# A change to a kernel

A Trainium2 kernel in Tile. Each change is traced through the code before it is run; then its result is given, and at the end why.

## The inputs

From the reference program:

~~~python
D_MODEL = 1024
BATCH = 1
SEQ = 256
DEPTH = 2
N_BRANCH = 4
BRANCH_W = 256
GM_GROUPS = 4
GM_CHUNK = 128
GM_GD = BRANCH_W // GM_GROUPS
POOL_WINDOWS = (2, 4, 8, 16)
POOL_GD = BRANCH_W // len(POOL_WINDOWS)
ATT_HEADS = 4
ATT_HD = BRANCH_W // ATT_HEADS
IDX_HEADS = 4
IDX_HD = 32
TOPK_MAX = 256
Q_BLOCK = 128
REL_BUCKETS = 32
REL_MAX_DIST = 128
CONV_K = 31
D_FF = 2816
EPS = 1e-6
IN_SIZES = (2 * BRANCH_W, BRANCH_W, BRANCH_W, BRANCH_W, BRANCH_W, IDX_HEADS * IDX_HD, IDX_HD, IDX_HEADS, 2 * BRANCH_W, N_BRANCH * D_MODEL)
IN_COLS = 2 * BRANCH_W + 4 * BRANCH_W + IDX_HEADS * IDX_HD + IDX_HD + IDX_HEADS + 2 * BRANCH_W + N_BRANCH * D_MODEL
HEAD_DIM = 64
ROPE_DIM = HEAD_DIM // 4
ROPE_THETA = 500000.0
NEG_INF = -1e30
RMS_EPS = 1e-6
NSA_HEADS = 4
NSA_CMP_LEN = 32
NSA_CMP_STRIDE = 16
NSA_CMP_HIDDEN = 128
NSA_SEL_LEN = 64
NSA_SEL_TOPK = 16
NSA_WINDOW = 512
NSA_FORCE_SCORE = 1e4
DIL_PATTERNS = ((128, 1), (512, 4), (2048, 16))
DIL_HEADS_PER_GROUP = 2
def setup_inputs(seed=0):
    out = dict(first_inputs(seed))
    for name, value in second_inputs(seed + 1).items():
        if name != "x":
            out[name + "_2"] = value
    return out
def setup_inputs(seed=0):
    import zlib
    import numpy as np
    out = dict(_drawn_inputs(seed))
    spreads = {}
    factors = {'gm_v_g': 3.156,
     'conv_b': 2.726,
     'conv_ln_b': 4.887,
     'ada_b_2': 5.201,
     'norm_g_2': 6.042,
     'nsa_cmp_pe_2': 8.0,
     'nsa_cmp_w1_2': 2.702,
     'fox_f_bias_2': 3.029}
    for name, (base, spread) in spreads.items():
        noise = np.random.default_rng([zlib.crc32(name.encode()), seed]).standard_normal(out[name].shape)
        drawn = base * np.exp(spread * noise) if base else spread * noise
        out[name] = jnp.asarray(drawn.astype(out[name].dtype))
    for name, factor in factors.items():
        out[name] = (out[name] * factor).astype(out[name].dtype)
    return out
~~~

## The kernel

This version passes the check below. Parts that the changes do not touch are left out, as marked.

~~~python
import math
from contextlib import ExitStack
import numpy as np
import concourse.bass as bass
import concourse.tile as tile
from concourse import mybir
from concourse._compat import with_exitstack
from concourse.bass_isa import ReduceOp
F32 = mybir.dt.float32
F32R = mybir.dt.float32r
BF = mybir.dt.bfloat16
AF = mybir.ActivationFunctionType
ALU = mybir.AluOpType
AX = mybir.AxisListType
PSUM = bass.MemoryType.PSUM
S = 256
D = 1024
DFF = 2816
NCH = DFF // 256
RAW_K = 2
RAW_BUFS = 4
HL_BUFS = 7
MAIN_BUFS = 12
SIDE_BUFS = {"at": 6, "gm": 3, "bt0": 2, "bt1": 2, "bt2": 2, "bt3": 2}
SKEW = 3
TAIL = 2
EARLY = 2
HELD = range(4, 6)
ADA_FROM, ADA_TO = 1, 8
CONST_AT = 2
GATES_FIRST = 2
POOL_TAPS = 19
LOW = 200
POOL_W = (2, 4, 8, 16)
BUCKET_START = list(range(16)) + [16, 19, 21, 24, 27, 31, 35, 40, 46, 52, 59, 67, 77, 87, 99, 113]
DILATED = ((128, 1), (512, 4), (2048, 16))
ROPE_FREQ = (1.0, 0.1939227432012558, 0.03760603070259094, 0.007292664609849453, 0.0014142135623842478,
             0.00027424818836152554, 5.3182957344688475e-05, 1.0313385246263351e-05)
NEG = -1e30
CAP = -1e38
TAKEN = -3e38
def tok(t):
    return slice(t * 128, (t + 1) * 128)
class Net:
    def __init__(self, tc, ctx, I):
        self.tc, self.nc, self.I = tc, tc.nc, I
        E = ctx.enter_context
        self.const = E(tc.tile_pool(name="const", bufs=1))
        self.wp = E(tc.tile_pool(name="wp", bufs=1))
        self.ap = E(tc.tile_pool(name="ap", bufs=1))
        self.sm = E(tc.tile_pool(name="sm", bufs=4))
        self.bp = None
        self.dram = E(tc.tile_pool(name="dram", bufs=1, space=bass.MemoryType.DRAM))
        self.mods = {}
        self.loads, self.last_norm, self.bg = 0, [], None
        self.ps = E(tc.tile_pool(name="ps", bufs=1, space=PSUM))
        nc = self.nc
        self.ident = self.const.tile([128, 128], F32, name="ident")
        nc.sync.dma_start(self.ident, I["c_ident"])
        self.mhalf = self.const.tile([128, 1], F32, name="mhalf")
        nc.vector.memset(self.mhalf, -0.5)
    def main(self, dt=F32, shape=(128, 512)):
        return self.ap.tile(list(shape), dt, name="main", bufs=MAIN_BUFS)
    def side(self, tag, dt=F32, shape=(128, 512)):
        return self.ap.tile(list(shape), dt, name=tag, bufs=SIDE_BUFS[tag])
    def mm(self, shape=(128, 512)):
        return self.ps.tile(list(shape), F32, name="mm", bufs=2)
    def tp(self, shape=(128, 4, 128)):
        return self.ps.tile(list(shape), F32, name="tp", bufs=2)
    def bank(self, shape=(128, 512)):
        return self.ps.tile(list(shape), F32, name="acc", bufs=4)
    def small(self, n, name, bufs=4):
        return self.sm.tile([128, n], F32, name=name, bufs=bufs)
    def bcast(self, name, off, n, out):
        a = self.I[name]
        self.nc.sync.dma_start(out, bass.AP(tensor=a.tensor, offset=a.offset + off, ap=[[0, 128], [1, n]]))
    def gain(self, name, row, tag):
        r = []
        for i in range(2):
            g = self.ap.tile([128, 512], F32, name=tag, bufs=2)
            self.bcast(name, row * D + i * 512, 512, g)
            r.append(g)
        return r
    def split(self, h, l, src):
        self.last_copy = self.nc.scalar.copy(h, src)
        self.last_split = self.nc.vector.tensor_tensor(l, src, h.bitcast(F32), op=ALU.subtract)
        return self.last_split
    def wload(self, src, n, width=512, early=0):
        nc = self.nc
        out = []
        for j in range(0, n, RAW_K):
            m = min(RAW_K, n - j)
            raw = self.wp.tile([128, RAW_K * 512], F32, name="raw", bufs=RAW_BUFS)
            nc.sync.dma_start(raw[:, :m * width], src[:, j * width:(j + m) * width])
            with ExitStack() as order:
# ... lines 96 to 100 left out
                        h, l = self.main(F32R), self.main(F32R)
                        self.split(h[:, :width], l[:, :width], raw[:, i * width:(i + 1) * width])
                        out.append((h[:, :width], l[:, :width]))
                else:
                    h = self.wp.tile([128, 1024], F32R, name="wh", bufs=HL_BUFS)
                    l = self.wp.tile([128, 1024], F32R, name="wl", bufs=HL_BUFS)
                    self.split(h[:, :m * width], l[:, :m * width], raw[:, :m * width])
                    out += [(h[:, i * width:(i + 1) * width], l[:, i * width:(i + 1) * width]) for i in range(m)]
            self.loads += 1
        return out
    def mm3(self, outs, xh, xl, ws, start, stop):
        nc = self.nc
        for o, (h, l) in zip(outs, ws):
            nc.tensor.matmul(o, xh, h, start=start, stop=False)
            nc.tensor.matmul(o, xh, l, start=False, stop=False)
        for o, (h, l) in zip(outs, ws):
            self.last_mm = nc.tensor.matmul(o, xl, h, start=False, stop=stop)
    def rstd(self, src, scale, eps=1e-6):
        nc = self.nc
        ss = self.small(2, "ss")
        for i, s in enumerate(src):
            junk = self.ap.tile([128, 512], BF, name="junk", bufs=1)
            nc.scalar.activation(junk[:, :s.shape[1]], s, AF.Square, scale=scale, accum_out=ss[:, i:i + 1])
        ms = self.small(1, "ms")
        if len(src) == 2:
            nc.vector.scalar_tensor_tensor(ms, ss[:, 0:1], eps, ss[:, 1:2], op0=ALU.add, op1=ALU.add)
        else:
            nc.vector.tensor_scalar(ms, ss[:, 0:1], eps, None, op0=ALU.add)
        return self.power(ms)
    def power(self, ms):
        r = self.small(1, "rs", 8)
        self.nc.gpsimd.tensor_tensor(r, ms, self.mhalf, op=ALU.pow)
        return r
    def transp(self, src, n, h, l):
        p = self.tp()
        for q in range(n):
            self.nc.tensor.transpose(p[:, q], src[:, q * 128:(q + 1) * 128], self.ident)
        self.split(h, l, p[:, :n])
    def newxT(self):
        return (self.ap.tile([128, 8, S], F32R, name="xTh", bufs=1),
                self.ap.tile([128, 8, S], F32R, name="xTl", bufs=1))
    def update1(self, t, acc, gpost, scale, eps):
        nc = self.nc
        us = []
        r = self.rstd(acc[t], scale, eps)
        for i, z in enumerate(acc[t]):
            u = self.side("bt3")
            nc.vector.tensor_tensor(u, z, gpost[i], op=ALU.mult)
            us.append(u)
        for u, x in zip(us, self.xs(t)):
            nc.vector.scalar_tensor_tensor(x, u, r, x, op0=ALU.mult, op1=ALU.add)
    def update2(self, t, acc, ga):
        nc = self.nc
        for i, x in enumerate(self.xs(t)):
            z = acc[t][i]
            nc.vector.tensor_tensor(z, z, ga[i], op=ALU.mult)
            nc.vector.tensor_tensor(x, x, z, op=ALU.add)
    def xs(self, t):
        return [self.x[t][:, i * 512:(i + 1) * 512] for i in range(2)]
    def put(self, y, xT, t, i):
        s = (slice(None), slice(4 * i, 4 * i + 4), tok(t))
        self.transp(y, 4, xT[0][s], xT[1][s])
    def norm1(self, t, xT, g):
        for i, x in enumerate(self.xs(t)):
            y = self.side("bt3")
            self.nc.vector.tensor_tensor(y, x, g[i], op=ALU.mult)
            self.put(y, xT, t, i)
        return self.rstd(self.xs(t), 1 / 32)
    def norm2(self, t, xT, g, sh):
        nc = self.nc
        ys = []
        for i, x in enumerate(self.xs(t)):
            y = self.side("bt3")
            nc.vector.tensor_tensor(y, x, g[i], op=ALU.mult)
            ys.append(y)
        r = self.rstd(self.xs(t), 1 / 32)
        for i, y in enumerate(ys):
            nc.vector.scalar_tensor_tensor(y, y, r, sh[i], op0=ALU.mult, op1=ALU.add)
            self.put(y, xT, t, i)
    def ffn(self, xT, rn, wgu, wdn):
        nc = self.nc
        xTh, xTl = xT
        acc = [[self.bank() for _ in range(2)] for t in range(2)]
        H, W, HC = {}, {}, {}
        def gu(c):
            w = self.wload(wgu[:, c * 4096:(c + 1) * 4096], 8, early=0 if c else EARLY)
            HC[c] = []
            pss = [self.mm() for _ in range(2)]
            steps = [(t, q) for t in range(2) for q in range(8)]
            for t, q in steps if c == 0 else sorted(steps, key=lambda s: s[1]):
                self.mm3([pss[t]], xTh[:, q, tok(t)], xTl[:, q, tok(t)], [w[q]], q == 0, q == 7)
            for t in range(2):
                ps = pss[t]
                g = self.side("at", F32, (128, 256))
                hc = self.side("gm", F32, (128, 256))
                if rn is None:
                    nc.scalar.activation(g, ps[:, :256], AF.Silu)
                    self.pace = nc.vector.tensor_tensor(hc, ps[:, 256:], g, op=ALU.mult)
                else:
                    nc.scalar.activation(g, ps[:, :256], AF.Silu, scale=rn[t])
                    self.pace = nc.vector.scalar_tensor_tensor(hc, ps[:, 256:], rn[t], g,
                                                               op0=ALU.mult, op1=ALU.mult)
                HC[c].append(hc)
                self.step(c)
        def tr(c):
            hh, hl = [self.side(f"bt{c % 4}", F32R, (128, 2, 2, 128)) for _ in range(2)]
            p = self.tp((128, 2, 2, 128))
            for t in range(2):
                for f in range(2):
                    nc.tensor.transpose(p[:, f, t], HC[c][t][:, f * 128:(f + 1) * 128], self.ident)
            self.pace = self.split(hh, hl, p)
            H[c] = (hh, hl)
            self.step(c)
        def dl(c):
            ww = self.wload(wdn[:, c * 2048:(c + 1) * 2048], 4)
            self.pace = self.last_split
            self.step(c + 1)
            W[c] = [(ww[2 * q], ww[2 * q + 1]) for q in range(2)]
        def dn(c, t, cols=slice(0, 2)):
            for q in range(2):
                self.mm3(acc[t][cols], H[c][0][:, q, t], H[c][1][:, q, t], W[c][q][cols],
                         c == 0 and q == 0, c == NCH - 1 and q == 1)
        first = NCH - SKEW
        for c in range(NCH):
            gu(c)
            if c == CONST_AT:
                self.soon()
            if c and c - 1 < first:
                dl(c - 1)
                dn(c - 1, 0)
# ... lines 231 to 239 left out
        self.acc = acc
# ... lines 241 to 247 left out
    def consts1(self):
        nc, I = self.nc, self.I
        self.rb = [self.bp.tile([128, 4, 128], F32, name=f"rb{j}") for j in range(2)]
        for j in range(2):
            nc.sync.dma_start(self.rb[j], I["c_relb"][:, j])
        self.tri = self.bp.tile([128, 128], F32, name="tri")
# ... lines 254 to 256 left out
        self.inv = self.bp.tile([128, 2, 16], F32, name="inv")
        nc.sync.dma_start(self.inv, I["c_inv"])
        self.pwbd = self.bp.tile([128, 2, 128], F32, name="pwbd")
        nc.vector.memset(self.pwbd, 0.0)
    def mix1(self, xT, rn, l):
        nc, I = self.nc, self.I
        xTh, xTl = xT
        sub = lambda nm: I[f"{nm}{l}"]
        pv = self.bp.tile([128, 2, 35], F32, name="pv", bufs=1)
        nc.sync.dma_start(pv, sub("m1_pv"))
        ws = self.ap.tile([128, 4, 128], F32, name="SH", bufs=2)
        nc.sync.dma_start(ws, sub("m1_ws"))
        wb = self.bp.tile([128, 4], F32, name="wb", bufs=1)
        nc.sync.dma_start(wb, sub("m1_wb"))
        gvg = self.bp.tile([128, 256], F32, name="gvg", bufs=1)
# ... lines 272 to 278 left out
        lnh = self.bp.tile([128, 2, 2], F32, name="lnh", bufs=1)
# ... lines 280 to 290 left out
        v = self.ap.tile([128, 2, 256], F32, name="SH", bufs=2)
        wi = self.bp.tile([128, 2, 4], F32, name="wi", bufs=1)
# ... lines 293 to 309 left out
        rb = self.bp.tile([128, S], F32, name="rbc", bufs=1)
# ... lines 311 to 327 left out
        ps = next(c0)
        qi = self.bp.tile([128, S], F32, name="qi", bufs=1)
        nc.vector.tensor_tensor(qi, ps[:, 0], rb, op=ALU.mult)
        kbd = [self.side("at", F32, (128, 2, S)) for _ in range(2)]
        for h in range(4):
            q = slice(32 * h, 32 * h + 32)
            if h % 2 == 0:
                nc.gpsimd.memset(kbd[h // 2], 0.0)
            nc.vector.tensor_tensor(kbd[h // 2][q, h % 2], ps[q, 1], rb[q], op=ALU.mult)
        ps = next(c0)
        qT = self.main(F32, (128, 2, S))
        nc.vector.tensor_tensor(qT, ps, rb2, op=ALU.mult)
        c1 = tchunk(1)
        ps = next(c1)
        kT = self.main(F32, (128, 2, S))
        nc.vector.tensor_tensor(kT, ps, rb2, op=ALU.mult)
        hT = self.bp.tile([128, 2, 30 + S], F32, name="cv", bufs=1)
        nc.gpsimd.memset(hT[:, :, :30], 0.0)
        ps = next(c1)
        gt = self.main(F32, (128, 2, S))
        nc.vector.tensor_tensor(gt, ps, rb2, op=ALU.mult)
        nc.scalar.activation(gt, gt, AF.Tanh, scale=0.5)
        c2 = tchunk(2)
        ps = next(c2)
        a = self.main(F32, (128, 2, S))
        nc.vector.scalar_tensor_tensor(a, ps, 0.5, rb2, op0=ALU.mult, op1=ALU.mult)
        nc.vector.scalar_tensor_tensor(hT[:, :, 30:], gt, 1.0, a, op0=ALU.add, op1=ALU.mult)
        ps = next(c2)
        pz = self.main(F32, (128, 2, S))
        nc.vector.tensor_tensor(pz, ps, rb2, op=ALU.mult)
        sel = []
        for t in range(2):
            ns = 128 * (t + 1)
            sc = self.bp.tile([128, S], F32, name="sc", bufs=2)
            rel = []
            for g in range(2):
                pb = self.bank((128, 2, S))
                nc.tensor.matmul(pb[:, :, :ns], qi[:, tok(t)], kbd[g][:, :, :ns],
                                 start=True, stop=True)
                a = self.side("at", F32, (128, 2, S))
                nc.scalar.activation(a[:, :, :ns], pb[:, :, :ns], AF.Relu, scale=32 ** -0.5)
                rel.append(a)
            nc.vector.tensor_scalar(sc[:, :ns], rel[0][:, 0, :ns], wi[:, t, 0:1], 0.0, op0=ALU.mult, op1=ALU.add)
# ... lines 371 to 380 left out
        for t in range(2):
            ns = 128 * (t + 1)
            po = self.bank((128, 2, 128))
            den, mx = self.small(4, "den"), self.small(4, "mx")
            for r in range(2):
                pb = self.bank((128, 2, S))
                for j in range(2):
                    nc.tensor.matmul(pb[:, j, :ns], qT[64 * r:64 * r + 64, j, tok(t)],
                                     kT[64 * r:64 * r + 64, j, :ns], start=True, stop=True)
                lg = self.side("at", F32, (128, 2, S))
                for j in range(2):
                    for u in range(t + 1):
# ... lines 393 to 406 left out
                for j in range(2):
                    for u in range(t + 1):
                        nc.tensor.transpose(p[:, 2 * u + j], lg[:, j, tok(u)], self.ident)
                pT = self.side("at", F32, (128, 2, 2, 128))
                nc.scalar.copy(pT[:, :t + 1], p[:, :2 * t + 2].rearrange("p (u j) n -> p u j n", j=2))
                for j in range(2):
                    for u in range(t + 1):
                        h = 2 * j + r
                        nc.tensor.matmul(po[64 * r:64 * r + 64, j], v[:, u, h * 64:(h + 1) * 64], pT[:, u, j],
                                         start=u == 0, stop=u == t)
            self.split(bT[2][0][:, :, tok(t)], bT[2][1][:, :, tok(t)], po)
        for t in range(2):
            z, sq = zs[t], self.side("gm")
            nc.scalar.activation(sq, z, AF.Square)
            nc.vector.tensor_scalar(sq, sq, 0.044715, 1.0, op0=ALU.mult, op1=ALU.add)
            nc.vector.tensor_tensor(sq, sq, z, op=ALU.mult)
            nc.scalar.activation(sq, sq, AF.Tanh, scale=math.sqrt(2.0 / math.pi))
            nc.vector.scalar_tensor_tensor(z, sq, 1.0, z, op0=ALU.add, op1=ALU.mult)
            r = self.rstd([z[:, 256:]], 1 / 16, 4e-6)
            nc.vector.scalar_tensor_tensor(sq[:, :256], z[:, 256:], r, gvg, op0=ALU.mult, op1=ALU.mult)
            pm = self.bank((128, 4, 64))
            for g in range(4):
                nc.tensor.matmul(pm[:, g], ws[:, g], sq[:, g * 64:(g + 1) * 64], start=True, stop=True)
            y = sq[:, 256:]
            nc.vector.tensor_tensor(y.rearrange("p (a b) -> p a b", a=4), pm,
                                    wb[:, :, None].to_broadcast([128, 4, 64]), op=ALU.add)
            nc.vector.scalar_tensor_tensor(y, y, 0.5, z[:, :256], op0=ALU.mult, op1=ALU.mult)
            self.transp(y, 2, bT[0][0][:, :, tok(t)], bT[0][1][:, :, tok(t)])
        e = 16 + S
        d = self.side("gm", F32, (128, 2, S))
        for c in range(2):
            P, s2, s4 = [self.bp.tile([128, e], F32, name=f"pl{j}", bufs=1) for j in range(3)]
            nc.gpsimd.memset(P[:, :16], 0.0)
            nc.gpsimd.tensor_copy(P[:, 16:], pz[:, c])
            nc.vector.tensor_tensor(s2[:, 1:], P[:, 1:], P[:, :e - 1], op=ALU.add)
            nc.vector.tensor_tensor(s4[:, 3:], s2[:, 3:], s2[:, 1:e - 2], op=ALU.add)
            if c:
                nc.vector.tensor_tensor(s2[:, 7:], s4[:, 7:], s4[:, 3:e - 4], op=ALU.add)
                nc.vector.tensor_tensor(s4[:, 15:], s2[:, 15:], s2[:, 7:e - 8], op=ALU.add)
            for k, (h, w) in enumerate(((slice(0, 64), s2), (slice(64, 128), s4))):
                nc.vector.tensor_tensor(d[h, c, :16], w[h, 16:32], self.inv[h, c], op=ALU.mult)
                nc.vector.scalar_tensor_tensor(d[h, c, 16:], w[h, 32:], 1.0 / POOL_W[2 * c + k], pz[h, c, 16:],
                                               op0=ALU.mult, op1=ALU.subtract)
        nc.vector.tensor_tensor(d[:, :, :16], d[:, :, :16], pz[:, :, :16], op=ALU.subtract)
        pb = self.bank((128, 2, S))
        for c in range(2):
            nc.tensor.matmul(pb[:, c], self.pwbd[:, c], d[:, c], start=True, stop=True)
        for c in range(2):
            nc.scalar.activation(bT[1][0][:, c], pb[:, c], AF.Identity, scale=pv[:, c, 32:33])
            nc.vector.scalar_tensor_tensor(bT[1][1][:, c], pb[:, c], pv[:, c, 32:33], bT[1][0][:, c].bitcast(F32),
                                           op0=ALU.mult, op1=ALU.subtract)
        low = self.tc.high_priority(offset=-LOW)
        low.__enter__()
        cv = self.bp.tile([128, 2, S], F32, name="cvt", bufs=1)
        for c in range(2):
            nc.vector.tensor_scalar(cv[:, c], hT[:, c, :S], pv[:, c, 0:1], pv[:, c, 31:32], op0=ALU.mult, op1=ALU.add)
            for j in range(1, 31):
                if c and j <= POOL_TAPS:
                    u = self.bp.tile([128, S], F32, name="tap", bufs=2)
                    nc.scalar.activation(u, hT[:, c, j:j + S], AF.Copy, scale=pv[:, c, j:j + 1])
                    nc.gpsimd.tensor_tensor(cv[:, c], cv[:, c], u, op=ALU.add)
                else:
                    nc.vector.scalar_tensor_tensor(cv[:, c], hT[:, c, j:j + S], pv[:, c, j:j + 1], cv[:, c],
                                                   op0=ALU.mult, op1=ALU.add)
        low.__exit__(None, None, None)
        p2 = self.tp((128, 2, S))
        for t in range(2):
            p = self.tp((128, 2, 128))
            for c in range(2):
                nc.tensor.transpose(p[:, c], cv[:, c, tok(t)], self.ident)
            st, mv = self.small(6, "bns"), self.small(2, "mv")
            pf = p.rearrange("p a b -> p (a b)")
            nc.vector.bn_stats(st, pf)
            nc.vector.bn_aggr(mv, st)
            ms = self.small(1, "ms")
            nc.vector.tensor_scalar(ms, mv[:, 1:2], 1e-6, None, op0=ALU.add)
            r = self.power(ms)
            n = self.side("gm")
            nc.vector.tensor_scalar(n[:, :256], pf, mv[:, 0:1], r, op0=ALU.subtract, op1=ALU.mult)
            for c in range(2):
                nc.tensor.transpose(p2[:, c, tok(t)], n[:, c * 128:(c + 1) * 128], self.ident)
        y, th = [self.side("gm", F32, (128, 2, S)) for _ in range(2)]
        for c in range(2):
            nc.scalar.activation(y[:, c], p2[:, c], AF.Identity, scale=pv[:, c, 33:34], bias=pv[:, c, 34:35])
            nc.scalar.activation(th[:, c], p2[:, c], AF.Tanh, scale=lnh[:, c, 0:1], bias=lnh[:, c, 1:2])
        nc.vector.scalar_tensor_tensor(y, th, 1.0, y, op0=ALU.add, op1=ALU.mult)
        nc.scalar.activation(bT[3][0], y, AF.Copy, scale=0.5)
        nc.vector.scalar_tensor_tensor(bT[3][1], y, 0.5, bT[3][0].bitcast(F32), op0=ALU.mult, op1=ALU.subtract)
        yield from finish(0)
    def merge(self, xT, rh, bT, wg, wbr, wo, order, nk):
# ... lines 497 to 499 left out
        G = {}
        def gates(u):
            i, n = divmod(u, nb)
            n = order[n]
            w = self.wload(wg[:, u * 4096:(u + 1) * 4096], 8)
            for t in range(2):
                ps = self.mm()
                for q in range(8):
                    self.mm3([ps], xTh[:, q, tok(t)], xTl[:, q, tok(t)], [w[q]], q == 0, q == 7)
                g = self.main()
                nc.scalar.activation(g, ps, AF.Tanh, scale=0.5 if rh is None else rh[t])
                G[i, n, t] = g
        yT = {}
        off = [0]
        def branches(i):
            y = [None, None]
            for n in order:
                w = self.wload(wbr[:, off[0] * 512:(off[0] + nk[n]) * 512], nk[n])
                off[0] += nk[n]
                for t in range(2):
# ... lines 520 to 525 left out
                    if y[t] is None:
                        y[t] = g
                    else:
                        nc.vector.tensor_tensor(y[t], y[t], g, op=ALU.add)
            for t in range(2):
# ... lines 531 to 533 left out
        def finish(done):
            for u in range(done, nb + GATES_FIRST):
                gates(u)
            branches(0)
            for u in range(nb + GATES_FIRST, 2 * nb):
                gates(u)
            branches(1)
            yield from last()
        def last():
            acc = [[self.bank() for _ in range(2)] for t in range(2)]
            w = self.wload(wo, 16)
            def out(q, t, cols=slice(0, 2)):
                h, l = yT[t, q // 4]
                self.mm3(acc[t][cols], h[:, q % 4], l[:, q % 4], w[2 * q:2 * q + 2][cols], q == 0, q == 7)
            self.acc = acc
            for t in range(2):
                for q in range(4):
# ... lines 551 to 561 left out
    def run(self, out):
        tc, nc, I = self.tc, self.nc, self.I
        self.x = [self.const.tile([128, D], F32, name=f"x{t}") for t in range(2)]
# ... lines 565 to 569 left out
        with tc.tile_pool(name="m1", bufs=1) as self.bp:
            steps = [(l, k) for l in range(2) for k in range(3)]
            for i, (l, k) in enumerate(steps):
                def soon(i=i, l=l, k=k):
                    if i == 0:
                        self.consts2()
                        self.consts1()
                    self.gpost = self.gain(("ffn1_post_g", "mix_post_g", "ffn2_post_g")[k], l, "GA")
                    if i < len(steps) - 1:
                        nl, nk = steps[i + 1]
                        self.g = self.gain(("ffn1_pre_g", "mix_pre_g", "ffn2_pre_g")[nk], nl, "G")
                self.soon = soon
                last = i == len(steps) - 1
                if k == 1:
                    gen = self.mix1(xT, rn, l)
                    upd = (1 / 32, 4e-6)
                else:
                    j = 1 + k // 2
                    gen = self.ffn(xT, rn, I[f"gu{l}{j}"], I[f"dn{l}{j}"])
                    upd = (1 / 16, 1e-6)
                nxT, rn = None, []
                for t in gen:
                    if t == 0:
                        if last:
                            vec = [self.mod(0, 0, 1, "G"), self.mod(0, 0, 0, "SH")]
                        nxT = self.newxT()
                    self.update1(t, self.acc, self.gpost, *upd)
                    if last:
                        self.norm2(t, nxT, *vec)
                    else:
                        rn.append(self.norm1(t, nxT, self.g))
                self.loads, self.last_norm = 0, [self.last_copy.ins, self.last_split.ins] if k else []
                xT = nxT
        with tc.tile_pool(name="m2", bufs=1) as self.bp:
            for i, (l, k) in enumerate(steps):
                def soon(i=i, l=l, k=k):
                    if i == 0:
                        self.mixconsts2()
                    self.ga = self.mod(l, k, 2, "GA")
                    if i == len(steps) - 1:
                        self.g = self.gain("final_norm_g_2", 0, "G")
                    else:
                        nl, nk = steps[i + 1]
                        self.vec = [self.mod(nl, nk, 1, "G"), self.mod(nl, nk, 0, "SH")]
                self.soon = soon
                last = i == len(steps) - 1
                if k == 1:
                    gen = self.mix2(xT, l)
                else:
                    gen = self.ffn(xT, None, I[f"gu2{l}{k // 2}"], I[f"dn2{l}{k // 2}"])
                nxT = None
                for t in gen:
                    self.update2(t, self.acc, self.ga)
                    if last:
                        ys = []
# ... lines 625 to 627 left out
                        r = self.rstd(self.xs(t), 1 / 32)
                        nc.scalar.activation(ys[0], ys[0], AF.Copy, scale=r)
                        nc.vector.tensor_scalar(ys[1], ys[1], r, None, op0=ALU.mult)
                        for h, y in enumerate(ys):
                            nc.sync.dma_start(out[0, tok(t), h * 512:(h + 1) * 512], y)
                    else:
                        nxT = nxT or self.newxT()
                        self.norm2(t, nxT, *self.vec)
                self.loads, self.last_norm = 0, [self.last_copy.ins, self.last_split.ins] if k else []
                xT = nxT
    def consts2(self):
        nc, I = self.nc, self.I
        c = self.const.tile([128, 8], F32, name="cin")
        nc.sync.dma_start(c, I["c_2"])
        self.cond = self.const.tile([128, 8], F32, name="cond")
        nc.scalar.activation(self.cond, c, AF.Silu)
        self.bg = self.ada()
    def ada(self):
        nc, I = self.nc, self.I
        wide = lambda tag, bufs, n=512: self.ap.tile([128, n], F32, name=tag, bufs=bufs)
        def row(name, off, out):
            a = I[name]
            nc.gpsimd.dma_start(out, bass.AP(tensor=a.tensor, offset=a.offset + off, ap=[[512, 1], [1, 512]]))
        jobs = [(l, j, v, i) for l in range(2) for j in range(3) for v in (1, 0, 2) for i in range(2)]
        part = [(job, k) for job in jobs for k in range(0, 8, 2)]
        col = lambda job: (3 * job[1] + job[2]) * D + job[3] * 512
        acc, g = {}, {}
        def load(job, k):
            l, j, v, i = job
            if k == 0:
                acc[job] = wide("adaa", 3)
                nc.gpsimd.memset(acc[job], 0.0)
                row("ada_b_2", l * 9 * D + col(job), acc[job][:1])
            if k == 6 and v == 1:
                g[job] = self.main()[:1]
                row("norm_g_2", (l * 3 + j) * D + i * 512, g[job])
            w = wide("adaw", 2, 1024)
            nc.sync.dma_start(w, I[f"ada{l}"][:, 8 * col(job) + k * 512:8 * col(job) + (k + 2) * 512])
            return w
        def finish(job, m):
            l, j, v, i = job
            with self.tc.issue_after(self.pace.ins):
                if v == 1:
                    nc.vector.scalar_tensor_tensor(m[:1], m[:1], 1.0, g[job], op0=ALU.add, op1=ALU.mult)
                elif v == 2:
                    nc.vector.tensor_scalar(m[:1], m[:1], 0.5, None, op0=ALU.mult)
            d = self.dram.tile([1, 512], F32, name=f"mod{l}{j}{v}{i}")
            nc.gpsimd.dma_start(d, m[:1])
            self.mods[job] = d
        w = load(*part[0])
        done = None
        for n, (job, k) in enumerate(part):
            nxt = load(*part[n + 1]) if n + 1 < len(part) else None
            with self.tc.issue_after(self.pace.ins):
                for q in range(2):
                    nc.vector.scalar_tensor_tensor(acc[job], w[:, q * 512:(q + 1) * 512],
                                                   self.cond[:, k + q:k + q + 1], acc[job],
                                                   op0=ALU.mult, op1=ALU.add)
            w = nxt
            if k == 4 and done:
                finish(*done)
            if k == 6:
                m = wide("adaa", 3)
                nc.gpsimd.partition_all_reduce(m, acc[job], 128, ReduceOp.add)
                done = (job, m)
            yield
        finish(*done)
        yield
    def step(self, c):
        if ADA_FROM <= c < ADA_TO and self.bg:
            next(self.bg, None)
    def mod(self, l, j, v, tag):
        r = []
        for i in range(2):
            m = self.ap.tile([128, 512], F32, name=tag, bufs=2)
            a = self.mods[l, j, v, i]
            self.nc.sync.dma_start(m, a.to_broadcast([128, 512]))
            r.append(m)
        return r
    def mixconsts2(self):
        nc, I = self.nc, self.I
        self.dmask = self.bp.tile([128, 3, S], F32, name="dmask")
        nc.sync.dma_start(self.dmask, I["c_dmask"])
        self.cmask = self.bp.tile([128, 2, 15], F32, name="cmask")
        nc.sync.dma_start(self.cmask, I["c_cmask"])
        self.cneg = self.bp.tile([128, 2, 15], F32, name="cneg")
        nc.vector.tensor_scalar(self.cneg, self.cmask, 1.0, -NEG, op0=ALU.subtract, op1=ALU.mult)
        self.tneg = self.bp.tile([128, 128], F32, name="tneg")
        nc.sync.dma_start(self.tneg, I["c_tri"])
        nc.vector.tensor_scalar(self.tneg, self.tneg, NEG, None, op0=ALU.mult)
        self.rope = self.bp.tile([128, 2, 2, 16], F32, name="rope")
        nc.sync.dma_start(self.rope, I["c_rope"])
        self.fold = self.bp.tile([32, 16], F32, name="fold")
        nc.sync.dma_start(self.fold, I["c_fold"])
        self.upto = self.bp.tile([128, S], F32, name="upto")
        nc.sync.dma_start(self.upto, I["c_upto"])
        oh = self.side("at", F32, (128, 3, 128))
        nc.sync.dma_start(oh, I["c_onehot"])
        self.oh = self.bp.tile([128, 3, 128], F32R, name="oh")
        nc.scalar.copy(self.oh, oh)
    def maxbias(self, src, n, axis):
        m = self.small(n, "mxn", 6)
        self.nc.vector.tensor_reduce(m, src, axis=axis, op=ALU.max, negate=True)
        b = self.small(n, "mb", 6)
        self.nc.vector.tensor_scalar(b, m, 0.125, None, op0=ALU.mult)
        return b
    def pT(self, srcs):
        nc = self.nc
        p = self.tp()
        for i, s in enumerate(srcs):
            nc.tensor.transpose(p[:, i], s, self.ident)
        o = self.side("at", F32, (128, 4, 128))
        nc.scalar.copy(o[:, :len(srcs)], p[:, :len(srcs)])
        return [o[:, i] for i in range(len(srcs))]
    def mix2(self, xT, l):
        nc, I = self.nc, self.I
        xTh, xTl = xT
        sub = lambda nm: I[f"{nm}{l}"]
        bp = self.bp
        fb = bp.tile([128, 6], F32, name="fb", bufs=1)
        self.bcast("fox_f_bias_2", l * 6, 6, fb)
        pe = bp.tile([128, 2, 16], F32, name="pe", bufs=1)
        nc.sync.dma_start(pe, sub("m2_pe"))
        w2 = bp.tile([128, 2, 2, 64], F32, name="w2", bufs=1)
        nc.sync.dma_start(w2, sub("m2_w2"))
        vsw = bp.tile([128, 2, 128], F32, name="vsw", bufs=1)
        gf = bp.tile([128, 2, 18], F32, name="gf", bufs=1)
        dv = bp.tile([128, 2, 384], F32, name="dv", bufs=1)
        fv = bp.tile([128, 2, 384], F32, name="fv", bufs=1)
# ... lines 757 to 759 left out
        def nchunk(c, w, width, t):
# ... lines 761 to 763 left out
            if c < 3:
                nh = 7 if c == 0 else 6
                zz = self.main()
                z[c][t] = zz
                if c == 0:
                    nc.scalar.copy(zz, ps)
                else:
                    nc.scalar.copy(zz[:, :384], ps[:, :384])
                    if c == 1:
                        nc.scalar.copy(vsw[:, t], ps[:, 384:])
                    else:
                        nc.scalar.copy(gf[:, t], ps[:, 384:])
                hd = zz[:, :nh * 64].rearrange("p (h d) -> p h d", d=64)
                r = [self.small(7 * 16, "rope", 2).rearrange("p (h d) -> p h d", d=16) for _ in range(2)]
                cs = [self.rope[:, t, i, None, :].to_broadcast([128, nh, 16]) for i in range(2)]
                nc.gpsimd.tensor_tensor(r[0][:, :nh], hd[:, :, :16], cs[0], op=ALU.mult)
                nc.gpsimd.tensor_tensor(r[1][:, :nh, :8], hd[:, :, 8:16], cs[1][:, :, :8], op=ALU.mult)
                nc.gpsimd.tensor_tensor(r[1][:, :nh, 8:], hd[:, :, :8], cs[1][:, :, 8:], op=ALU.mult)
                nc.gpsimd.tensor_tensor(hd[:, :, :16], r[0][:, :nh], r[1][:, :nh], op=ALU.add)
            else:
                nc.scalar.copy((dv if c == 3 else fv)[:, t], ps)
        bT = [[self.side(f"bt{n}", F32R, (128, w, S)) for _ in range(2)] for n, w in enumerate((2, 1, 3))]
        gates, finish = self.merge(xT, None, bT, sub("m2_zg"), sub("m2_br"), sub("m2_wo"), (0, 1, 2), [2, 1, 3])
        for t in range(2):
# ... lines 788 to 794 left out
        cT = [bp.tile([128, 258], F32, name=f"cT{j}", bufs=1) for j in range(2)]
# ... lines 796 to 845 left out
        nc.scalar.activation(af, af, AF.Exp, scale=-1.0)
# ... lines 847 to 856 left out
        kcm = bp.tile([128, 16], F32, name="kcm", bufs=1)
        vbd = bp.tile([128, 4, 64], F32, name="vbd", bufs=1)
        nc.gpsimd.memset(vbd, 0.0)
        for j in range(2):
            R = self.side("gm", F32, (128, 16, 16))
            V = cT[j][:, 1:257].rearrange("p (n m) -> p n m", m=16)
# ... lines 863 to 865 left out
            RR = self.side("gm", F32R, (128, 16, 2, 16))
            self.split(RR[:, :, 0], RR[:, :, 1], R)
            w1 = []
            for g in range(2):
                raw = self.wp.tile([128, 1024], F32, name="raw", bufs=RAW_BUFS)
                nc.sync.dma_start(raw, sub("m2_w1")[:, j, 8 * g:8 * g + 8].rearrange("p m n -> p (m n)"))
                for i, nm in enumerate(("wh", "wl")):
                    w = self.wp.tile([128, 2, 512], F32R, name=nm, bufs=HL_BUFS)
# ... lines 874 to 879 left out
            zz = bp.tile([32, 2, 128], F32, name="zz", bufs=1)
# ... lines 881 to 901 left out
        for t in range(2):
            ns = 128 * (t + 1)
            po = self.bank((128, 128))
            for hh in range(2):
                rows = slice(64 * hh, 64 * hh + 64)
                pb = [self.bank((128, 2, S)), self.bank((128, S))]
                for g in range(3):
                    nc.tensor.matmul(pb[0][:, g, :ns] if g < 2 else pb[1][:, :ns],
                                     dqk[g][rows, 0, tok(t)], dqk[g][rows, 1, :ns], start=True, stop=True)
                ks = slice(128, 256) if t == 0 else slice(0, 256)
                mx, den = self.small(2, "dmx"), self.small(2, "dden")
                nc.vector.tensor_tensor(pb[0][:, :, :ns], pb[0][:, :, :ns], self.dmask[:, :2, ks], op=ALU.add)
# ... lines 914 to 916 left out
                mb = self.maxbias(mx, 1, AX.X)
                pa, pbt = self.side("at", F32, (128, 2, S)), self.side("at", F32, (128, S))
                nc.scalar.activation(pa[:, :, :ns], pb[0][:, :, :ns], AF.Exp, scale=0.125, bias=mb,
                                     accum_out=den[:, 0:1])
                nc.scalar.activation(pbt[:, :ns], pb[1][:, :ns], AF.Exp, scale=0.125, bias=mb,
                                     accum_out=den[:, 1:2])
                ds, rd = self.small(1, "ds"), self.small(1, "rdd")
# ... lines 924 to 926 left out
                nc.vector.tensor_scalar(pbt[:, :ns], pbt[:, :ns], rd, None, op0=ALU.mult)
                pt = self.pT([pa[:, g, tok(u)] for g in range(2) for u in range(t + 1)])
                pt += self.pT([pbt[:, tok(u)] for u in range(t + 1)])
                n = 3 * (t + 1)
                for i in range(n):
                    g, u = divmod(i, t + 1)
                    nc.tensor.matmul(po[rows], dv[:, u, (2 * g + hh) * 64:(2 * g + hh + 1) * 64], pt[i],
                                     start=i == 0, stop=i == n - 1)
            self.split(bT[1][0][:, 0, tok(t)], bT[1][1][:, 0, tok(t)], po)
        for t in range(2):
            ns = 128 * (t + 1)
            po = self.bank((128, 3, 128))
            for b in range(3):
                for r in range(2):
                    h = 2 * b + r
                    rows = slice(64 * r, 64 * r + 64)
                    pb = self.bank((128, S))
                    nc.tensor.matmul(pb[:, :ns], fqk[b][rows, 0, tok(t)], fqk[b][rows, 1, :ns], start=True, stop=False)
                    nc.tensor.matmul(pb[:, :ns], self.oh[rows, b], ch[rows, :ns], start=False, stop=False)
                    nc.tensor.matmul(pb[:, :ns], self.oh[rows, b], cl[rows, :ns], start=False, stop=True)
                    nc.vector.tensor_tensor(pb[:, tok(t)], pb[:, tok(t)], self.tneg, op=ALU.add)
                    mb = self.maxbias(pb[:, :ns], 1, AX.X)
                    p, den = self.side("at", F32, (128, S)), self.small(1, "ds")
                    nc.scalar.activation(p[:, :ns], pb[:, :ns], AF.Exp, scale=0.125, bias=mb, accum_out=den)
                    rd = self.small(1, "rdd")
                    nc.vector.reciprocal(rd, den)
                    nc.vector.tensor_scalar(p[:, :ns], p[:, :ns], rd, None, op0=ALU.mult)
                    pt = self.pT([p[:, tok(u)] for u in range(t + 1)])
                    for u in range(t + 1):
                        nc.tensor.matmul(po[rows, b], fv[:, u, h * 64:(h + 1) * 64], pt[u], start=u == 0, stop=u == t)
            self.split(bT[2][0][:, :, tok(t)], bT[2][1][:, :, tok(t)], po)
        gs = bp.tile([128, 2, 4, 3], F32, name="gs", bufs=1)
        gsf = gs.rearrange("p t h c -> p t (h c)")
        nc.scalar.activation(gsf, gf[:, :, :12], AF.Tanh, scale=0.5)
        nc.vector.tensor_scalar(gsf, gsf, 0.5, 0.5, op0=ALU.mult, op1=ALU.add)
        pcm = bp.tile([128, 2, 4, 32], F32, name="pcm", bufs=1)
        nc.gpsimd.memset(pcm, 0.0)
        cl4 = self.side("gm", F32, (128, 2, 2, 2, 16))
        for r in range(2):
            pb = self.bank((128, 2, 2, 16))
# ... lines 967 to 975 left out
        nc.vector.tensor_tensor(c8, c8, mx[:, :, None].to_broadcast([128, 8, 15]), op=ALU.subtract)
        nc.scalar.activation(c8, c8, AF.Exp, scale=0.125)
        for r in range(2):
            nc.vector.tensor_tensor(pcm.rearrange("p t (j r) n -> p r t j n", r=2)[:, r, :, :, :15],
# ... lines 980 to 988 left out
        for t in range(2):
            ns = 128 * (t + 1)
            pct = self.pT([pcm[:, t].rearrange("p h n -> p (h n)")])
            po = self.bank((128, 2, 128))
            for j in range(2):
                nc.tensor.matmul(po[:, j], vbd[:, 2 * j:2 * j + 2].rearrange("p h d -> p (h d)"), pct[0],
                                 start=j == 0, stop=False)
            for h in range(4):
                j, r = divmod(h, 2)
                rows = slice(64 * r, 64 * r + 64)
                pb = self.bank((128, 2, S))
                nc.tensor.matmul(pb[:, :, :ns], qT[rows, j, tok(t)], ksw[rows, :, :ns], start=True, stop=True)
                nc.vector.tensor_tensor(pb[:, :, tok(t)], pb[:, :, tok(t)],
                                        self.tneg[:, None, :].to_broadcast([128, 2, 128]), op=ALU.add)
                mb = self.maxbias(pb[:, :, :ns], 2, AX.X)
                p, den = self.side("at", F32, (128, 2, S)), self.small(2, "dden")
                for c in range(2):
                    nc.scalar.activation(p[:, c, :ns], pb[:, c, :ns], AF.Exp, scale=0.125, bias=mb[:, c:c + 1],
                                         accum_out=den[:, c:c + 1])
                rd = self.small(2, "rd")
                nc.vector.reciprocal(rd, den)
                nc.vector.tensor_tensor(rd, rd, gs[:, t, h, 1:], op=ALU.mult)
                for c in range(2):
                    nc.vector.tensor_scalar(p[:, c, :ns], p[:, c, :ns], rd[:, c:c + 1], None, op0=ALU.mult)
                pt = self.pT([p[:, c, tok(u)] for c in range(2) for u in range(t + 1)])
                n = 2 * (t + 1)
                for i in range(n):
                    c, u = divmod(i, t + 1)
                    nc.tensor.matmul(po[rows, j], vsw[:, u, 64 * c:64 * c + 64], pt[i], start=False, stop=j == 1 and i == n - 1)
            self.split(bT[0][0][:, :, tok(t)], bT[0][1][:, :, tok(t)], po)
        yield from finish(0)
def np_consts():
    i = np.arange(128)
    c = {"c_ident": np.eye(128, dtype=np.float32),
         "c_tri": (i[None, :] > i[:, None]).astype(np.float32)}
    inv = np.zeros((128, 2, 16), np.float32)
    cnt = np.arange(1, 17, dtype=np.float32)
    for g, w in enumerate(POOL_W):
        inv[(g % 2) * 64:(g % 2) * 64 + 64, g // 2] = np.float32(1.0) / np.minimum(cnt, np.float32(w))
    c["c_inv"] = inv
    d = 128 + i[:, None] - np.arange(S)[None, :]
    ok = [(d >= 0) & (d <= w) & (d % r == 0) for w, r in DILATED]
    c["c_dmask"] = np.ascontiguousarray(np.where(np.stack(ok, 1), np.float32(0), np.float32(NEG)))
    t = np.arange(S).reshape(2, 128).T
    c["c_cmask"] = np.ascontiguousarray((16 * np.arange(15) + 31 <= t[:, :, None]).astype(np.float32))
    ang = (np.arange(S, dtype=np.float32)[:, None] * np.array(ROPE_FREQ, np.float32)).astype(np.float32)
    cos, sin = np.cos(ang), np.sin(ang)
    rope = np.stack([np.concatenate([cos, cos], 1), np.concatenate([-sin, sin], 1)], 1)
    c["c_rope"] = np.ascontiguousarray(rope.reshape(2, 128, 2, 16).transpose(1, 0, 2, 3).astype(np.float32))
    c["c_fold"] = np.concatenate([np.eye(16, dtype=np.float32)] * 2)
    c["c_upto"] = (np.arange(S)[None, :] >= i[:, None]).astype(np.float32)
    oh = np.zeros((128, 3, 128), np.float32)
    for h in range(6):
        oh[64 * (h % 2) + h, h // 2] = -8.0
    c["c_onehot"] = oh
    return c
def kmajor(w):
    k, n = w.shape
    return np.ascontiguousarray(w.reshape(k // 128, 128, n).transpose(1, 0, 2).reshape(128, -1))
def lay_gu(w):
    return np.ascontiguousarray(w.reshape(8, 128, 2, NCH, 256).transpose(1, 3, 0, 2, 4).reshape(128, -1))
# ... lines 1050 to 1073 left out
def lay_relb(rel_bias):
    bucket = np.searchsorted(np.asarray(BUCKET_START), np.arange(S), side="right") - 1
    i = np.arange(128)
    out = []
    for base in (0, 128):
        n = np.maximum(base + i[:, None] - i[None, :], 0)
        out.append(rel_bias[bucket[n]].transpose(0, 2, 1))
    return np.ascontiguousarray(np.stack(out, 1))
# ... lines 1082 to 1109 left out
PLAIN = ("x", "ffn1_pre_g", "ffn1_post_g", "mix_pre_g", "mix_post_g", "ffn2_pre_g", "ffn2_post_g", "gm_v_g",
         "pool_w", "ada_b_2", "norm_g_2", "final_norm_g_2", "fox_f_bias_2")
@with_exitstack
def tile_kernel(ctx: ExitStack, tc: tile.TileContext, ins, out):
    Net(tc, ctx, ins).run(out)
def kernel(**inputs):
# ... lines 1116 to 1127 left out
    ins = {k[3:]: nc.dram_tensor(k, v.shape, mybir.dt.from_np(v.dtype), kind="ExternalInput").ap()
           for k, v in arrays.items()}
    out = nc.dram_tensor("out_x", (1, S, D), F32, kind="ExternalOutput").ap()
# ... lines 1131 to 1135 left out
~~~

## The check

Each version is built for the chip and then run in the instruction-level simulator with its race detector on. The run must end, and the outputs must be finite and agree with the reference within bounds. A version can fail by a data race, a semaphore race, a deadlock, NaN or inf, wrong values, a read of memory that it has not written, or a refusal by the build. The simulator fills memory that was never written with NaN and refuses most reads of bytes that still belong to an earlier tile. Tile gives a tile its slot at its first write; tiles of one tag take their slots in the order in which the code first writes them, while other ready work may be reordered; a deadlock over slots is found when the kernel is built. The race detector takes semaphore waits and drains, with what follows from them, as order. Queue order serves between TensorE's matmuls and transposes, except in the row-tile case below; on another engine it does not order a compute instruction's write after an earlier compute instruction's read, whatever the distance. It also counts as data races, when nothing orders them, two engines on one PSUM bank and 32-partition quadrant, reads included; two matmuls from different row tiles of one tiling mode into one bank and quadrant; and two Pool instructions in which different Q7 cores both read or both write the same 16 partitions, the cores being counted from each operand's start partition. A wait on an engine's compute instruction covers its earlier compute instructions. Most reads of SBUF or PSUM bytes last written under another tensor's name are refused, padding included.

## Change 1, to the kernel above

~~~diff
--- before.py
+++ after.py
@@ -24,6 +24,7 @@
 SIDE_BUFS = {"at": 6, "gm": 3, "bt0": 2, "bt1": 2, "bt2": 2, "bt3": 2}
 SKEW = 3
 TAIL = 2
+ADAB = 2
 EARLY = 2
 HELD = range(4, 6)
 ADA_FROM, ADA_TO = 1, 8
@@ -119,7 +120,7 @@
         nc = self.nc
         ss = self.small(2, "ss")
         for i, s in enumerate(src):
-            junk = self.ap.tile([128, 512], BF, name="junk", bufs=1)
+            junk = self.side("at", BF)
             nc.scalar.activation(junk[:, :s.shape[1]], s, AF.Square, scale=scale, accum_out=ss[:, i:i + 1])
         ms = self.small(1, "ms")
         if len(src) == 2:
@@ -435,7 +436,8 @@
         e = 16 + S
         d = self.side("gm", F32, (128, 2, S))
         for c in range(2):
-            P, s2, s4 = [self.bp.tile([128, e], F32, name=f"pl{j}", bufs=1) for j in range(3)]
+            P = self.side("gm", F32, (128, e))
+            s2, s4 = [self.bp.tile([128, e], F32, name=f"pl{j}", bufs=1) for j in range(2)]
             nc.gpsimd.memset(P[:, :16], 0.0)
             nc.gpsimd.tensor_copy(P[:, 16:], pz[:, c])
             nc.vector.tensor_tensor(s2[:, 1:], P[:, 1:], P[:, :e - 1], op=ALU.add)
@@ -655,7 +657,7 @@
         def load(job, k):
             l, j, v, i = job
             if k == 0:
-                acc[job] = wide("adaa", 3)
+                acc[job] = wide("adaa", ADAB)
                 nc.gpsimd.memset(acc[job], 0.0)
                 row("ada_b_2", l * 9 * D + col(job), acc[job][:1])
             if k == 6 and v == 1:
@@ -687,7 +689,7 @@
             if k == 4 and done:
                 finish(*done)
             if k == 6:
-                m = wide("adaa", 3)
+                m = wide("adaa", ADAB)
                 nc.gpsimd.partition_all_reduce(m, acc[job], 128, ReduceOp.add)
                 done = (job, m)
             yield
~~~

### Trace

1. Hunks in order.
   - A new constant `ADAB = 2`.
   - In `rstd`, `junk` leaves its own one-buffer tag for `self.side("at", BF)`: tag `at`, six slots, shape [128, 512] bf16.
   - In the pooling part of `mix1`, `P` leaves `pl0` for tag `gm` (three slots), shape (128, 272) F32. `s2` and `s4` become `pl0` and `pl1`.
   - In `load`, `acc[job] = wide("adaa", ADAB)`: tag `adaa` goes from three slots to two.
   - In `ada`, `m = wide("adaa", ADAB)` gets the same count on the same tag.

2. `junk` in `at`. One tile is 1024 bytes per partition, below the 2048 of the other `at` tiles, so the slot size holds. The writer is a ScalarE Square and nothing reads `junk`, so each slot is released once its activation ends. Can an `rstd` stall on six slots? The printed holders in `ffn` are `g`, consumed by the next VectorE multiply. In `mix1`, `kbd`, `rel`, `lg` and `pT` are all consumed before the gating loop. `junk` holds its slot only for its activation, and these holders are consumed without waiting for a later `rstd`, so likely no cycle comes from it.

3. `P` in `gm`. 272 × 4 = 1088 bytes fits a 2048-byte slot. First writes in code order: `sq` for t=0, `sq` for t=1, then `P` (c=0) by the memset, `d` by `d[h, c, :16]`, then `P` (c=1). Does `d` being created before `P` matter? The slot goes at first write, so `d` and one `P` tile are live together, beside any `sq` tile still in use. Each `P` is last read by `nc.vector.tensor_tensor(s2[:, 1:], P[:, 1:], P[:, :e - 1], op=ALU.add)`, which needs no later `gm` tile. Both pieces, `:16` and `16:`, are written before that read. The renamed `pl0` and `pl1` cover the same columns as before. This closes without a fault.

4. `adaa` with two slots, run by hand. `jobs` puts job0 = (0,0,1,0) first and job1 = (0,0,1,1) next; each has parts k = 0, 2, 4, 6.
   - Before the loop, `w = load(*part[0])` has k == 0. `nc.gpsimd.memset(acc[job], 0.0)` is the first write of acc[job0], which takes slot 0.
   - n=0, 1, 2: the prefetched parts are job0 with k=2, 4, 6. None makes an `adaa` tile.
   - n=3: `nxt = load(*part[n + 1])` runs first, for part[4] = (job1, 0). Its memset first-writes acc[job1], which takes slot 1.
   - Still n=3: the two `scalar_tensor_tensor` operations finish acc[job0]. Then k == 6, and `nc.gpsimd.partition_all_reduce(m, acc[job], 128, ReduceOp.add)` is the first write of m0, the third `adaa` tile.

5. Can m0 have a slot? Slot 0 belongs to acc[job0], whose last reader is that very `partition_all_reduce`. It is released only after the instruction that needs the slot. Slot 1 belongs to acc[job1], which is accumulated at n=4 to 7 and last read by the `partition_all_reduce` at n=7.

6. Could reordering free slot 1 first? The n=7 reduce first-writes m1, and before it at n=7 `load` first-writes acc[job2]. Both come after m0 in the tag's order, so they cannot take a slot before m0. Could the memset of acc[job1] fall behind m0 instead? First writes of one tag keep code order, and `load` stands above the reduce. Even then m0 and acc[job0] would be the two live tiles, but that order is not available. The three live tiles are acc[job0], acc[job1] and m0, which is the old count of three.

7. Is this code reached? `soon` at c == `CONST_AT` = 2 in the first `ffn` calls `consts2`, which sets `self.bg = self.ada()`. `step` advances it for c from 1 to 7, twice per `gu` and again from `tr` and `dl`. The fourth `next` reaches n=3, well inside the first `ffn`. Lines left out of `ffn` do not remove the `step` calls printed in `gu`.

8. Weighing. The `junk` and `P` moves close. The `adaa` cut makes m0 wait on acc[job0], which waits on m0's own writer, while acc[job1] waits on a tile after m0 in the same tag. The cycle holds on every schedule and is expected to appear as a slot deadlock while the kernel is built, before any simulated value exists.

Verdict before the run: it deadlocks (chance of passing: 3 in 100).

### Result

The version deadlocked.

~~~text
DeadlockException: Deadlock detected!
Tile adaa_627 (needed by I-628, InstPartitionAllReduce from kernel.py::693) is waiting for a slot of tag 'adaa' (without tag= or offset=, a tile's tag is its name) of pool 'ap' (bufs=2); all of that tag's slots are held by adaa_486, adaa_620.
Tile adaw_831 (needed by I-832, InstDMACopy from kernel.py::667) is waiting for a slot of tag 'adaw' (without tag= or offset=, a tile's tag is its name) of pool 'ap' (bufs=2); all of that tag's slots are held by adaw_776, adaw_794.
Tile GA_9645 (needed by I-9646, InstDMACopy from kernel.py::77) is waiting for a slot of tag 'GA' (without tag= or offset=, a tile's tag is its name) of pool 'ap' (bufs=2); all of that tag's slots are held by GA_7290, GA_7292.
Tile main_8445 (needed by I-8446, InstActivation from kernel.py::512) is waiting for a slot of tag 'main' (without tag= or offset=, a tile's tag is its name) of pool 'ap' (bufs=12); all of that tag's slots are held by main_4200, main_4361, main_5718, main_5871, main_610, main_6634, main_760, main_8262, main_8289, main_8340, main_8367, main_8418.
Tile wh_8545 (needed by I-8547, InstTensorCopy from kernel.py::86) is waiting for a slot of tag 'wh' (without tag= or offset=, a tile's tag is its name) of pool 'wp' (bufs=7); all of that tag's slots are held by wh_8449, wh_8455, wh_8461, wh_8467, wh_8527, wh_8533, wh_8539.
Tile mm_8498 (needed by I-8499, InstMatmult from kernel.py::115) is waiting for a slot of tag 'mm' (without tag= or offset=, a tile's tag is its name) of pool 'ps' (bufs=2); all of that tag's slots are held by mm_8420, mm_8471.
Tile raw_8621 (needed by I-8622, InstDMACopy from kernel.py::95) is waiting for a slot of tag 'raw' (without tag= or offset=, a tile's tag is its name) of pool 'wp' (bufs=4); all of that tag's slots are held by raw_8543, raw_8603, raw_8609, raw_8615.
[cut]
~~~

## Trying a fix

Steps 4 and 5 found it: `adaa_627` is m0, and `adaa_486` and `adaa_620` are acc[job0] and acc[job1]. The other printed waits likely follow; the message is cut. `ADAB = 2` is the fault: the tag needs three slots, and both uses share that constant.

~~~diff
--- before.py
+++ after.py
@@ -25,5 +25,5 @@
 SKEW = 3
 TAIL = 2
-ADAB = 2
+ADAB = 3
 EARLY = 2
 HELD = range(4, 6)
~~~

With three slots m0 is written beside both accumulators; its reduce then frees acc[job0] for acc[job2], and `finish` at k == 4 frees m0 before m1 is needed. Space stays below the original total, since `junk` and one `pl` tile remain gone. The remaining risk is a slot cycle in `at` or `gm` that this deadlock hid: `sq`, `P` and `d` need at most three `gm` slots, and nothing reads `junk`, so a pass is very likely. Chance of passing: 93 in 100.

The patched version passed the check.

The pass confirms that a third `adaa` slot ends the deadlock and that no slot cycle in `at` or `gm` lay behind it; the patched version was not run on a chip, and the two moves were checked together only. The patch cures the fault and gives up the cut from three `adaa` slots to two. Loading the next part after the reduce when k == 6 might keep two slots, untested.

## Why change 1 failed

The deciding rule is Tile's, stated with the check: a tile gets its slot at its first write, in code order within the tag. A slot is freed only after its tile's last accessor, so a reduce cannot write into the slot of the tile that it reads. Before the change the third slot covered this: the prefetched accumulator, the finished one and the reduce's output all fitted.

On a chip. The build stops while the instructions are being ordered, so no program exists and nothing reaches a chip.

The trace in hindsight. Steps 4 and 5 decided it, and the message settles the doubt in step 6, whether reordering could free a slot. Two side details are inexact. Step 2 gives the other `at` tiles 2048 bytes, but `g` in `ffn`, at (128, 256) F32, has 1024. In the first `ffn` the `step` calls of `gu(1)` and `gu(2)` advance nothing, because `self.soon()` sets `self.bg` only after `gu(2)`; the fourth `next` still reaches n=3.

The failing build did not settle steps 2 and 3, since it stopped before all instructions were ordered. The patched version keeps `junk` in `at` and `P` in `gm` and passes, which bears out their outcome, though not each reason given. Step 2 lists holders only for `ffn` and `mix1`, not the `at` users in `mix2`. Step 7 leans partly on `ffn`, which has left-out lines, but the printed `step` calls suffice.

To carry over. When a buffer count of a tag is cut, take each instruction that first-writes a tile of the tag and count the tiles of the tag written earlier whose last use cannot come before it. A prefetched tile may be one of them, and an input of that tag which the instruction itself reads always is. These tiles and the new one each need a slot.
